# A change to a kernel

A Trainium2 kernel in raw Bass. Each change is traced through the code before it is run; then its result is given, and at the end why.

## The inputs

From the reference program:

~~~python
D_MODEL = 1024
BATCH = 1
SEQ = 512
DEPTH = 2
ROPE_THETA = 10000.0
QBLOCK = 128
NORM_EPS = 1e-6
NEG_INF = -1e30
MLA_HEADS = 8
MLA_Q_LORA = 384
MLA_KV_LORA = 256
MLA_NOPE = 64
MLA_ROPE = 32
MLA_V = 64
SWA_HEADS = 8
SWA_KV_HEADS = 2
SWA_HD = 64
SWA_WINDOW = 128
DIFF_HEADS = 4
DIFF_HD = 64
FOX_HEADS = 8
FOX_HD = 64
FORGET_BIAS_MEAN = 3.0
EVEN_WIDTH = MLA_HEADS * MLA_V + SWA_HEADS * SWA_HD
ODD_WIDTH = DIFF_HEADS * 2 * DIFF_HD + FOX_HEADS * FOX_HD
EVEN_SPLITS = [MLA_Q_LORA, MLA_KV_LORA, MLA_ROPE, SWA_HEADS * SWA_HD,
               SWA_KV_HEADS * SWA_HD, SWA_KV_HEADS * SWA_HD, EVEN_WIDTH]
ODD_SPLITS = [DIFF_HEADS * 2 * DIFF_HD, DIFF_HEADS * 2 * DIFF_HD, DIFF_HEADS * 2 * DIFF_HD,
              FOX_HEADS * FOX_HD, FOX_HEADS * FOX_HD, FOX_HEADS * FOX_HD, FOX_HEADS, ODD_WIDTH]
EVEN_IN = sum(EVEN_SPLITS)
ODD_IN = sum(ODD_SPLITS)
DEPTH_2 = 1
HEAD_DIM = D_MODEL // 16
NSA_HEADS = 6
NSA_KV_GROUPS = 2
CMP_BLOCK = 32
CMP_STRIDE = 16
def setup_inputs(seed=0):
    out = dict(first_inputs(seed))
    for name, value in second_inputs(seed + 1).items():
        if name != "x":
            out[name + "_2"] = value
    return out
def setup_inputs(seed=0):
    import zlib
    import numpy as np
    out = dict(_drawn_inputs(seed))
    spreads = {}
    factors = {'b_ada': 2.783,
     'g_pre': 4.689,
     'g_post': 5.957,
     'ev_q_norm': 8.0,
     'ev_kv_norm': 8.0,
     'ev_sinks': 8.0,
     'od_subln': 8.0,
     'cmp_pos_2': 8.0,
     'w_ck1_2': 4.346,
     'w_ck2_2': 4.326,
     'hg_norm_w_2': 5.814,
     'rel_bias_2': 4.435}
    for name, (base, spread) in spreads.items():
        noise = np.random.default_rng([zlib.crc32(name.encode()), seed]).standard_normal(out[name].shape)
        drawn = base * np.exp(spread * noise) if base else spread * noise
        out[name] = jnp.asarray(drawn.astype(out[name].dtype))
    for name, factor in factors.items():
        out[name] = (out[name] * factor).astype(out[name].dtype)
    return out
~~~

## The kernel

This version passes the check below. Parts that the changes do not touch are left out, as marked.

~~~python
from contextlib import ExitStack
import math
import numpy as np
import concourse.bass as bass
from concourse import mybir
F32 = mybir.dt.float32
ALU = mybir.AluOpType
ACT = mybir.ActivationFunctionType
AX = mybir.AxisListType
P = 128
D = 1024
S = 512
T = S // P
KT = D // P
# ... lines 15 to 17 left out
MN = 64
# ... lines 19 to 23 left out
CB, CS = 32, 16
NC = (S - CB) // CS + 1
SBH, HGH = 4, 6
ALPHA = 2 ** 0.25
LN_EPS = 1e-5
# ... lines 29 to 37 stand in the diff
    n = np.maximum(dist, 0)
    large = 16 + (np.log(np.maximum(n, 1).astype(np.float32) / np.float32(16))
                  / np.float32(math.log(128 / 16)) * np.float32(16)).astype(np.int32)
# ... lines 41 to 44 left out
def constants():
# ... lines 46 to 54 left out
    c["causal"] = np.concatenate([zero, np.where(k <= q, 0, NEG).astype(np.float32)], 1)
    c["strict"] = np.concatenate([zero, np.where(k < q, 0, NEG).astype(np.float32)], 1)
    c["window"] = np.concatenate([np.where(k > q, 0, NEG), np.where(k <= q, 0, NEG)], 1).astype(np.float32)
# ... lines 58 to 64 stand in the diff
    c["levels"] = np.concatenate(lev, 1).astype(np.float32)
    end = np.arange(NC) * CS + CB - 1
    ok = (np.arange(S)[:, None] >= end[None, :]).astype(np.float32)
# ... lines 68 to 70 left out
def finish_tile(L, i):
    return [("mT", L, i, 0), ("mT", L, i, 1), ("y", L, i, 0), ("y", L, i, 1)]
def next_input(L, i):
    return [("hT", L, i, 0), ("hT", L, i, 1)]
EARLY = 5
# ... lines 76 to 114 left out
def filler_schedule(L):
    names = [t for _, tiles in FILLERS[L] for t in tiles]
    counts, done = [], []
    for n, steps in SPREAD[L]:
        mine, names = names[:n], names[n:]
# ... lines 120 to 139 left out
    def transposes(name):
        jobs.extend((name, i) for i in range(T))
# ... lines 142 to 241 left out
            kept["gate", c[2]] = slots[c]
            kept["ada"] = turn % RING
    return slots
# ... lines 245 to 251 stand in the diff
def two_block_kernel(nc, A, C, out):
    jobs, chunks, chunk_end = pr_plan()
    prn = {name: n for n, name in enumerate(jobs)}
    beside = {t for L in range(3) for _, tiles in FILLERS[L] for t in tiles}
    beside |= {("gate0", 0, 0), ("gate1", 0, 0), ("gate1", 0, 1), ("nz", 0)}
    bank_of, nth, per_bank, turn = [], [], [0] * 8, [0, 0]
    for name in jobs:
        few = name in beside or name[0] in ("kbT", "st", "mE", "ye") or name[:2] in (("mT", 2), ("y", 2))
# ... lines 260 to 264 left out
    with ExitStack() as ctx:
# ... lines 266 to 269 left out
        def sem(name):
            return ctx.enter_context(nc.semaphore(name))
        PR = [bank(f"PR{i}") for i in range(2)]
        SCB = ctx.enter_context(nc.psum_tensor("SC", [P, 1024], F32))
        PTB = ctx.enter_context(nc.psum_tensor("PT", [P, 1024], F32))
        SC = [SCB[:, 0:512], SCB[:, 512:1024]]
        PT = [PTB[:, 0:512], PTB[:, 512:1024]]
        GB = [v[:, :].rearrange("p (r n) -> p r n", r=2) for v in (SCB, PTB)]
        OB = [bank(f"OB{i}") for i in range(2)]
# ... lines 279 to 281 left out
        hT = sb("hT", [P, KT, S])
        tok = sb("tok", [P, T, D])
# ... lines 284 to 287 left out
        d1 = sb("d1", [P, 512])
        d2 = sb("d2", [P, 512])
        d3 = sb("d3", [P, 512])
# ... lines 291 to 312 left out
        ss = sb("ss", [P, 8])
        rv = sb("rv", [P, 8])
        rr = sb("rr", [P, 8])
        rt = sb("rt", [P, 8])
        lamr = sb("lamr", [P, 4, 64])
        lam = sb("lam", [P, 8])
# ... lines 319 to 325 left out
        arena = sb("arena", [P, 17984])
# ... lines 327 to 344 left out
        a2 = carve([("nqT", (3, S), P), ("ksT", (S,), P), ("kwT", (S,), P), ("vs", (T, P), P),
                    ("vw", (T, P), P), ("B", (NSH, S), P), ("sbq", (2, S), P), ("sbk", (2, S), P),
                    ("sbv", (T, 256), P), ("hgt", (T * NSH * NC,), P), ("hq", (3, S), P),
                    ("key", (3, S), P), ("b", (3, S), P), ("hi", (T, 384), P),
# ... lines 349 to 351 left out
        kvC = {n: arena[:, o:o + 1024].rearrange("p (g t) -> p g t", g=NG)
               for n, o in (("k", 6656), ("v", 7680))}
        relrow = arena[0:NSH, 16384:17024]
        onehot_r = arena[0:33, 17024:17664]
# ... lines 356 to 372 stand in the diff
        levels = grow[:, 0:GW]
        lng = arena[:, 7680:8704]
        lnb = arena[:, 8704:9728]
# ... lines 376 to 381 left out
        bgate = arena[:, 13440:14464]
# ... lines 383 to 390 left out
        pr_free = [sem(f"pr_free{i}") for i in range(8)]
# ... lines 392 to 399 left out
        hg_in = sem("hg_in")
# ... lines 401 to 406 left out
        act_seq = sem("act_seq")
# ... lines 408 to 412 left out
        sq_s = sem("sq_s")
# ... lines 414 to 427 left out
        mean_s = sem("mean_s")
# ... lines 429 to 444 left out
        y_s = sem("y_s")
        ye_s = sem("ye_s")
        yr_s = sem("yr_s")
# ... lines 448 to 457 stand in the diff
        po_v = sem("po_v")
        po_e = sem("po_e")
        plan = [attention_plan(L) for L in range(3)]
        s_no, v_no, g_no, last_v = {}, {}, {}, {}
        s_units, v_units = [], []
        for L in range(3):
            for g, (kind, i, vus) in enumerate(plan[L]):
                for j, sus in enumerate(vus):
                    v_no[L, g, j] = len(v_units)
# ... lines 467 to 476 left out
        def steps(L):
            mine = [v for v, e in enumerate(v_units) if e[0] == L]
# ... lines 479 to 531 left out
        def take(eng, name):
            p = prn[name]
            eng.wait_ge(pr_done, p + 1)
            return JB[bank_of[p]]
        def drained(eng, name):
            p = prn[name]
            for b in range(8):
                got = [q for q in range(max(0, p - 15), p + 1) if bank_of[q] == b]
                if got:
                    eng.wait_ge(pr_free[b], nth[got[-1]])
        def banks_back(eng, name):
            for b in range(2, 8):
                last = [q for q in range(prn[name] + 1) if bank_of[q] == b][-1]
                eng.wait_ge(pr_free[b], nth[last])
        def freed(eng, name):
            p = prn[name]
            eng.wait_ge(pr_free[bank_of[p]], nth[p])
        def used(eng, name):
            eng.wait_ge(pr_done, prn[name] + 1)
# ... lines 551 to 602 left out
        def _(sp):
            for n, c in enumerate(chunks):
# ... lines 605 to 607 left out
                if c == ("w", "gate0", 0):
                    used(sp, ("ukv", T - 1, 1))
                    sp.dma_start(bgate, rows(A["b_ada"], D, 2 * D)).then_inc(row_in, 16)
                    sp.dma_start(gpost, rows(A["g_post"], D)).then_inc(row_in, 16)
                    drained(sp, ("relrow", 1))
                    sp.dma_start(one, relrow).then_inc(rel_out, 16)
                if c == ("ada", 1, 4):
                    drained(sp, ("adag", 0, 1))
                    sp.dma_start(bgate, rows(A["b_ada"], D, ADA + 2 * D)).then_inc(row_in, 16)
                    sp.dma_start(gpost, rows(A["g_post"], D, D)).then_inc(row_in, 16)
                for where, src in chunk_parts(c)[2]:
# ... lines 619 to 622 left out
                    sp.dma_start(dst, src).then_inc(w_in[slot[c]], 16)
                if c == ("w", "fk"):
                    sp.wait_ge(rel_out, 16)
                    sp.dma_start(scr, bass.AP(one.tensor, one.offset, [[640, NSH], [0, P], [1, 640]])).then_inc(rep_out, 16)
# ... lines 627 to 640 left out
        def _(pe):
            count = [0]
            def begin(name):
# ... lines 644 to 646 left out
                if nth[p] > 1:
                    pe.wait_ge(pr_free[bank_of[p]], nth[p] - 1)
# ... lines 649 to 660 left out
            def feature_major(name, W, c0, m=P):
                b = begin(name)
                contract(b[0:m, :], lambda k: W[:, k, c0:c0 + m], lambda k: hT[:, k, :], KT).then_inc(pr_done, 1)
            def transposes(name, srcs, m=P):
                b = begin(name)
                for j, s in enumerate(srcs):
                    tr = pe.transpose(b[0:m, j * P:j * P + P], s, ident[:, :])
                tr.then_inc(pr_done, 1)
# ... lines 669 to 681 left out
            def tile_matmuls(name):
# ... lines 683 to 700 left out
                if kind == "ye":
# ... lines 702 to 704 left out
                    W = weights(("wo", 2, h))
                    b = begin(name)
                    for k in range(EARLY):
                        mm = pe.matmul(b[:, :], tok[:, i, k * P:k * P + P], W[:, k, :], start=(k == 0), stop=(k == EARLY - 1))
                        if k == EARLY - 1:
                            mm.then_inc(pr_done, 1)
# ... lines 711 to 715 left out
                W = None if kind in ("adac", "adag") else weights(("wo", L, h) if kind == "y" else chunk_of[name])
                b = begin(name)
                if kind == "adac":
# ... lines 719 to 722 left out
                    mm.then_inc(pr_done, 1)
# ... lines 724 to 732 left out
                if kind == "adas":
                    w = P // STRIPS
                    for k in range(KT):
# ... lines 736 to 738 left out
                        if k == KT - 1:
                            mm.then_inc(pr_done, 1)
# ... lines 741 to 743 left out
                for k in range(KT):
# ... lines 745 to 753 left out
                    if k == KT - 1:
                        mm.then_inc(pr_done, 1)
# ... lines 756 to 759 left out
            def make_hT(upto=KT, first=0):
# ... lines 761 to 764 left out
                if upto == KT:
                    drained(pe, ("hT", 0, KT - 1))
            def attention(L):
                def values(v):
# ... lines 769 to 781 left out
                    mm.then_inc(pv_done, 1)
# ... lines 783 to 821 left out
            def output_tile(i):
                b = begin(("mT", 2, i, 0))
                for k in range(EARLY, KT):
                    if k == EARLY:
                        pe.wait_ge(hof, i + 1)
                    tr = pe.transpose(b[:, (k - EARLY) * P:(k - EARLY + 1) * P], tok[:, i, k * P:k * P + P], ident[:, :])
                    if k == KT - 1:
                        tr.then_inc(pr_done, 1)
                    yield
                freed(pe, ("mT", 2, i, 0))
                for h in range(2):
                    W = weights(("wo", 2, h))
                    b = begin(("y", 2, i, h))
                    for k in range(EARLY, KT):
                        mm = pe.matmul(b[:, :], hT[:, k, i * P:i * P + P], W[:, k, :], start=(k == EARLY), stop=(k == KT - 1))
                        if k == KT - 1:
                            mm.then_inc(pr_done, 1)
                        yield
            def last_tile(L):
                pe.wait_ge(ob_free, g_no[L, len(plan[L]) - 1] + 1)
                pe.wait_ge(masked, sum(e[0] <= L for e in s_units))
                for r in range(2):
                    pe.wait_ge(pt_ev[r], (sum(e[0] <= L for e in v_units) + 1 - r) // 2)
# ... lines 845 to 854 left out
            for c in range(4):
                if c == 3:
                    make_hT(upto=HT_FIRST)
                W = weights(("ada", 0, c))
                b = begin(("adas", 0, c))
                w = P // STRIPS
                for k in range(KT):
                    j = k % STRIPS
                    mm = pe.matmul(b[w * j:w * j + w, :], cond[:, k:k + 1].to_broadcast([P, w]), W[:, k, :],
                                   start=(k < STRIPS), stop=(k >= KT - STRIPS))
                mm.then_inc(pr_done, 1)
                freed(pe, ("adas", 0, c))
                b = begin(("adac", 0, c))
                for m in range(4):
                    mm = pe.matmul(b[:, m:m + 1], (d1, d2)[c % 2][:, m * P:m * P + P], pick[:, :],
                                   start=True, stop=True)
                mm.then_inc(pr_done, 1)
            make_hT(first=HT_FIRST)
            W = weights(("w", "cq"))
            for i in range(T):
                token_major(("cq", i), W, i, 0, 384)
            W = weights(("w", "ckv"))
# ... lines 877 to 891 left out
            for w, src, K, n, tr_name, tile in (("uq", a0["cqT"], 3, 384, "mqT", qtok),
                                                ("ukv", a0["ckvT"], 2, 512, "mkT", ktok)):
                W = weights(("w", w))
# ... lines 895 to 903 left out
            def roped(name, n, nt, tile):
                W = weights(("w", name[0]))
# ... lines 906 to 924 left out
            W = weights(("w", "dv"))
# ... lines 926 to 932 left out
            W = weights(("w", "kvc"))
# ... lines 934 to 943 left out
            W = weights(("w", "kw"))
# ... lines 945 to 947 left out
            W = weights(("w", "nq"))
            for m in range(3):
                feature_major(("nq", m), W, m * P)
            for n, name in (("k", "ckh"), ("v", "cvh")):
                W = weights(("w", f"c{n}1"))
# ... lines 953 to 969 left out
            for r in range(2):
                pe.wait_ge(pt_ev[r], (len(v_units) + 1 - r) // 2)
            for c in range(T):
# ... lines 973 to 998 stand in the diff
                    if m == 0:
                        if c >= 2:
                            pe.wait_ge(hof, c - 1)
# ... lines 1002 to 1010 stand in the diff
                                       a2["hi"][:, c, h * MN:h * MN + MN],
                                       start=(c == 0), stop=(c == 0 or r == 1))
                    mm.then_inc(ho_done, 1)
                beside_it = output_tile(c - 1) if c else (None for name in heads_ahead(T - 1) for _ in tile_matmuls(name))
# ... lines 1015 to 1029 left out
                if c < T - 1:
                    drained(pe, ("kbT", c))
                    b = begin(("st", c))
                    for m in range(3):
                        mm = pe.matmul(b[:, m * P:m * P + P], kbT[:, m * P:m * P + P],
                                       a2["hi"][:, c, m * P:m * P + P], start=True, stop=True)
                    mm.then_inc(pr_done, 1)
# ... lines 1037 to 1039 left out
        def _(act):
            seen = Ticks()
            def link(ins):
                n = seen.next("act_seq")
                ins.then_inc(act_seq, 1)
                act.wait_ge(act_seq, n)
            def give(ins, s, value):
                ins.then_inc(s, 1)
                act.wait_ge(s, value)
            def release(ins, name):
                p = prn[name]
                give(ins, pr_free[bank_of[p]], nth[p])
            def hear(s, key):
                act.wait_ge(s, seen.next(key))
            def say(ins, s, key):
                give(ins, s, seen.next(key))
            def copy(dst, src, scale=1.0):
                return act.activation(dst, src, ACT.Copy, scale=scale)
            def rsqrt(n=1):
                hear(rs_v, "rs_v")
                link(act.activation(rr[:, 0:n], rv[:, 0:n], ACT.Ln))
                say(act.activation(rr[:, 0:n], rr[:, 0:n], ACT.Exp, scale=-0.5), rs_e, "rs_e")
# ... lines 1062 to 1075 left out
            def hT_even():
                act.wait_ge(mod_s, 1)
                for k in range(0, KT, 2):
                    b = take(act, ("hT", 0, k))
                    release(act.activation(hT[:, k, :], b[:, :], ACT.Identity, scale=acol[:, k:k + 1],
                                           bias=modc[:, k:k + 1]), ("hT", 0, k))
            def input_half(L, i):
# ... lines 1083 to 1088 left out
                else:
                    for k in range(4):
                        ins = act.activation(hT[:, k, t], b[:, k * P:k * P + P], ACT.Identity, scale=acol[:, k:k + 1],
                                             bias=modc[:, k:k + 1])
# ... lines 1093 to 1155 left out
            def forget_tile(m):
                key, u = a2["key"][:, m, :], a2["b"][:, m, :]
# ... lines 1158 to 1167 left out
            def attention(L):
# ... lines 1169 to 1175 left out
                def close_behind(v):
                    if v >= 1 and v_units[v - 1][0] == L and last_v[L, v_units[v - 1][1]] == v - 1 \
                            and v_units[v - 1][3][0][0] == "dif":
                        rsqrt(DH)
                    for chain in chains:
                        next(chain, None)
                for r_, (v, (_, g, j, sus), new) in enumerate(steps(L)):
                    for s in new:
# ... lines 1184 to 1200 left out
                        give(act.activation(pb[:, s % NP, 0:n], zm[:, s % 2, 0:n], ACT.Exp,
                                            bias=nmax[:, row, c:c + 1], scale=-1.0,
                                            accum_out=rsum[:, row, c:c + 1]), p_done, s + 1)
                        if su[0] == "swa":
                            link(act.activation(esink[:, row, c:c + 1], sink[:, 0, c:c + 1], ACT.Exp,
                                                bias=nmax[:, row, c:c + 1]))
# ... lines 1207 to 1214 left out
                    give(copy(pts[0:r, v % 2, 0:w], PT[v % 2][0:r, 0:w]), pt_ev[v % 2], v // 2 + 1)
                    if r_ < len(schedule[L][1]):
                        for name in schedule[L][1][r_]:
# ... lines 1218 to 1220 left out
                    if L == 2 and r_ in HG_EARLY:
                        exponentials(HG_EARLY.index(r_))
                close_behind(v)
# ... lines 1224 to 1242 stand in the diff
                for chain in chains:
                    for _ in chain:
                        pass
# ... lines 1246 to 1249 left out
                say(act.activation(stage[:, 0:D], tok[:, i, :], ACT.Square, accum_out=ss[:, 0:1]), sq_s, "sq_s")
                rsqrt()
# ... lines 1252 to 1256 left out
            for src in (A["c"], A["b_ada"][0:1, 0:2 * D], A["b_ada"][1:2, 0:2 * D], A["g_pre"],
                        A["ev_q_norm"], A["ev_kv_norm"], A["cmp_pos_2"][0]):
                n = int(np.prod(src.shape)) // P
                act.dma_start(vrows[at:at + n, :], bass.AP(src.tensor, src.offset, [[P, n], [1, P]])).then_inc(v_in, 16)
# ... lines 1261 to 1271 left out
            act.dma_start(lamr[:, :, :], bass.AP(A["od_lambda"].tensor, 0, [[0, P], [64, 4], [1, 64]])).then_inc(c_in, 16)
# ... lines 1273 to 1281 left out
            for name, nk, dst, g in (("cqT", 3, a0["cqT"], qn), ("ckvT", 2, a0["ckvT"], kvn)):
                for i in range(T):
                    b = take(act, (name, i))
                    for k in range(nk):
                        ins = act.activation(dst[:, k, i * P:i * P + P], b[:, k * P:k * P + P], ACT.Copy,
                                             scale=g[:, k:k + 1])
# ... lines 1288 to 1338 left out
            act.dma_start(levels, C["levels"]).then_inc(hg_in, 16)
            act.dma_start(hgnorm, rows(A["hg_norm_w_2"], 384)).then_inc(hg_in, 16)
# ... lines 1341 to 1356 left out
            for m in range(3):
                b = take(act, ("nq", m))
                release(copy(a2["nqT"][:, m, :], b[:, :], MN ** -0.5), ("nq", m))
            for _ in range(2):
                hear(ge_b, "ge_b")
                say(act.activation(d2[:, 0:NG * NC], d2[:, 0:NG * NC], ACT.Exp,
                                   scale=-2.0 * math.sqrt(2.0 / math.pi)), ge_a, "ge_a")
            tile_done(("nz", 0))
            attention(2)
# ... lines 1366 to 1372 stand in the diff
                        used(act, ("st", c - 1))
                    release(copy(kbT, b[:, 0:384]), ("kbT", c))
                if c:
# ... lines 1376 to 1390 stand in the diff
                freed(act, ("y", 2, i, h))
                ins = act.activation(tok[:, i, w], ybuf2[:, i % 2, w], ACT.Copy, accum_out=ss[:, 4 + h:5 + h])
                if h == 0:
                    link(ins)
            say(ins, ln_q, "ln_q")
            hear(ln_m, "ln_m")
            say(act.activation(tok[:, i, :], ybuf2[:, i % 2, :], ACT.Square, bias=lam[:, 7:8], accum_out=ss[:, 4:5]),
                ln_q, "ln_q")
            rsqrt()
        @block.gpsimd
        def _(pool):
            seen = Ticks()
            def own(ins):
                n = seen.next("pool_own")
                ins.then_inc(pool_own, 1)
                pool.wait_ge(pool_own, n)
# ... lines 1407 to 1413 left out
            def tt(dst, a, b, op):
                return pool.tensor_tensor(dst, a, b, op)
            def halves(v, l, off, ref=False):
                h = 1 << l
                dims = [list(d) for d in v.ap]
# ... lines 1419 to 1446 stand in the diff
                if i == 0:
                    pool.wait_ge(ln_in, 32)
                yb = ybuf2[:, i % 2, :]
                own(tt(yb, yb, lng, ALU.mult))
                tt(x[:, i, :], yb, lnb, ALU.add).then_inc(x_s, 1)
                pool.wait_ge(x_s, 2 * T + i + 1)
            nsa = [g for g, e in enumerate(plan[2]) if e[0] != "sb"][-1]
# ... lines 1454 to 1456 left out
            differences(0)
            drained(pool, ("hq", 2))
            operands(0)
# ... lines 1460 to 1472 stand in the diff
            def link(ins):
                n = seen.next("dve_seq")
                ins.then_inc(dve_seq, 1)
                dve.wait_ge(dve_seq, n)
            def give(ins, s, value):
                ins.then_inc(s, 1)
                dve.wait_ge(s, value)
            def release(ins, name):
                p = prn[name]
                give(ins, pr_free[bank_of[p]], nth[p])
            def hear(s, key):
                dve.wait_ge(s, seen.next(key))
            def say(ins, s, key):
                give(ins, s, seen.next(key))
            def tt(dst, a, b, op):
                return dve.tensor_tensor(dst, a, b, op)
            def ts(dst, a, s1, op0, s2=None, op1=None):
                if op1 is None:
                    return dve.tensor_scalar(dst, a, s1, None, op0)
                return dve.tensor_scalar(dst, a, s1, s2, op0, op1)
            def stt(dst, a, s, b, op0, op1):
                return dve.scalar_tensor_tensor(out=dst, in0=a, scalar=s, in1=b, op0=op0, op1=op1)
            def rsqrt(src, n, width, eps):
                say(ts(rv[:, 0:n], src, 1.0 / width, ALU.mult, eps, ALU.add), rs_v, "rs_v")
                newton(n)
# ... lines 1498 to 1503 left out
            def square_sum(i):
                link(dve.tensor_tensor_reduce(out=tok[:, i, :], in0=x[:, i, :], in1=x[:, i, :], scale=1.0,
                                              scalar=0.0, op0=ALU.mult, op1=ALU.add,
                                              accum_out=lam_ss[:, i:i + 1]))
# ... lines 1508 to 1521 left out
            def residual_ahead(i, h):
                b, w = take(dve, ("ye", i, h)), slice(512 * h, 512 * h + 512)
                release(stt(x[:, i, w], x[:, i, w], ALPHA, b[:, :], ALU.mult, ALU.add), ("ye", i, h))
# ... lines 1525 to 1536 left out
            def chain_newton(c):
                hear(po_e, "po_e")
                link(tt(rt[:, c], rr[:, c], rr[:, c], ALU.mult))
                link(tt(rt[:, c], rt[:, c], rv[:, c], ALU.mult))
                link(ts(rt[:, c], rt[:, c], -0.5, ALU.mult, 1.5, ALU.add))
                link(tt(rr[:, c], rr[:, c], rt[:, c], ALU.mult))
            def residual_chain(L, i):
                c, yb = slice(6 + i % 2, 7 + i % 2), tok[:, i, :]
# ... lines 1545 to 1566 left out
            def modulation(L, c):
                b = take(dve, ("adac", L, c))
                if c == 0 and L:
                    drained(dve, ("hT", L - 1, KT - 1))
# ... lines 1571 to 1595 left out
            def sigmoid(name, c0, n):
# ... lines 1597 to 1599 left out
                say(ts(t[:, 0:n], b[:, c0:c0 + n], -SIG_CLAMP, ALU.max), sil_c, "sil_c")
                return b, t
            def silu(name, c0, n, dst):
                b, t = sigmoid(name, c0, n)
                late.append((name, dst, b[:, c0:c0 + n], t[:, 0:n]))
            def finish_gates():
# ... lines 1606 to 1611 stand in the diff
                if kind in ("gate0", "gate1"):
                    silu(name, 0, 512, tok[:, i, 512 * name[1]:512 * name[1] + 512])
# ... lines 1614 to 1667 left out
            def forget_tile(m):
                f, key, u, v = a2["hq"][:, m, :], a2["key"][:, m, :], a2["b"][:, m, :], a2["hgt"][:, 0:S]
# ... lines 1670 to 1690 left out
            def finish_group(L, g, part=0):
# ... lines 1692 to 1694 left out
                ob, row = OB[no % 2], no % 16
# ... lines 1696 to 1741 left out
            def attention(L):
# ... lines 1743 to 1753 left out
                def finish_weights(v, g, sus):
# ... lines 1755 to 1764 left out
                    if sus[-1][0] == "cmp":
                        dve.wait_ge(p_done, s + 1)
                        give(tt(pb[:, s % NP, 0:n], pb[:, s % NP, 0:n], a2["cmpok"][:, plan[L][g][1], 0:n], ALU.mult),
                             post, post_no[v] + 1)
                def close_behind(v):
                    if late_group:
                        finish_group(*late_group.pop(), part=1)
                    if v >= 1 and v_units[v - 1][0] == L and last_v[L, v_units[v - 1][1]] == v - 1:
                        finish_group(L, v_units[v - 1][1])
                    for chain in chains:
                        next(chain, None)
# ... lines 1776 to 1781 stand in the diff
                        row, c = g_no[L, sg] % 16, su[1]
                        if su[0] != "sb":
# ... lines 1784 to 1788 left out
                        if su[0] == "sb":
                            give(tt(z, SC[s % 2][:, 0:n], mask, ALU.add), masked, s + 1)
# ... lines 1791 to 1794 left out
                        give(dve.tensor_tensor_reduce(out=z, in0=SC[s % 2][:, 0:n], in1=mask, scale=-scale,
                                                      scalar=start, op0=ALU.add, op1=ALU.min,
                                                      accum_out=nmax[:, row, c:c + 1]), masked, s + 1)
                    if s_units[-1][0] == L and s_no[sus[-1]] + LOOK >= len(s_units) - 1:
                        stick_tail()
# ... lines 1800 to 1806 stand in the diff
                            tile_done(name)
                close_behind(v)
                finish_group(L, len(plan[L]) - 1)
            def last_tile(L):
                i = T - 1
                yb = tok[:, i, :]
# ... lines 1813 to 1853 left out
            for n in range(2):
                ins = dve.tensor_tensor_reduce(out=lamr[:, 2 * n, :], in0=lamr[:, 2 * n, :], in1=lamr[:, 2 * n + 1, :],
                                               scale=1.0, scalar=0.0, op0=ALU.mult, op1=ALU.add,
                                               accum_out=lam[:, n:n + 1])
# ... lines 1858 to 1934 left out
            def blocks(n):
                for g in range(NG):
                    src = kvC[n][:, g, 0:S]
                    src = bass.AP(src.tensor, src.offset, [list(src.ap[0]), [2, 16], [CS, NC]])
# ... lines 1939 to 1951 left out
            for name, dst in (("ckh", a2["hk"]), ("cvh", a2["hv"])):
# ... lines 1953 to 1961 left out
                release(tt(dst, d1[:, 0:n], d2[:, 0:n], ALU.mult), (name,))
# ... lines 1963 to 1969 left out
            finish_gates()
            attention(2)
# ... lines 1972 to 2044 stand in the diff
            hear(ln_q, "ln_q")
            say(ts(lam[:, 7:8], ss[:, 4:5], ss[:, 5:6], ALU.add, -1.0 / D, ALU.mult), ln_m, "ln_m")
            dve.wait_ge(ln_in, 32)
            link(stt(x[:, i, :], ybuf2[:, i % 2, :], lam[:, 7:8], lng, ALU.add, ALU.mult))
            hear(ln_q, "ln_q")
            rsqrt(ss[:, 4:5], 1, D, LN_EPS)
            for h in range(2):
                w = slice(512 * h, 512 * h + 512)
                give(stt(x[:, i, w], x[:, i, w], rr[:, 0:1], lnb[:, w], ALU.mult, ALU.add), out_s, h + 1)
# ... lines 2054 to 2062 left out
def widen(v, n):
    return bass.AP(v.tensor, v.offset, [list(d) for d in v.ap] + [[0, n]])
# ... lines 2065 to 2092 left out
~~~

## The check

Each version is built for the chip and then run in the instruction-level simulator with its race detector on. The run must end, and the outputs must be finite and agree with the reference within bounds. A version can fail by a data race, a semaphore race, a deadlock, NaN or inf, wrong values, a read of memory that it has not written, or a refusal by the build. The simulator fills memory that was never written with NaN and refuses most reads of bytes that still belong to an earlier tile.

## Change 1, to the kernel above

~~~diff
--- before.py
+++ after.py
@@ -29,9 +29,9 @@
 LOG_FLOOR = float(np.log(np.float32(1e-30)))
 CLAMP = 80.0
 NLEV = 7
-HB = 64
+HB = 32
 HP = 3
-GW = NLEV * HB
+GW = 6 * HB
 ADA = 3 * D
 def bucket_onehots():
     dist = np.arange(-511, 513)
@@ -58,7 +58,7 @@
     c["ident"] = np.eye(P, dtype=np.float32)
     lev = []
     s, t = np.arange(P)[:, None] % HB, np.arange(HB)[None, :]
-    for l in range(NLEV - 1):
+    for l in range(GW // HB - 1):
         h = 1 << l
         lev.append((s // (2 * h) == t // (2 * h)) & (s % (2 * h) < h) & (t % (2 * h) >= h))
     lev.append(s == t)
@@ -245,7 +245,7 @@
 WCOLS = KT * 512
 SIG_CLAMP = 44.0
 NP = 4
-HG_EARLY = (78, 84)
+HG_EARLY = (75, 82)
 LOOK = 2
 _CONSTS = ["cos_head", "sin_head", "cos_lat", "sin_lat", "causal", "strict", "window", "ident",
            "levels", "cmp_ok", "onehot_r"]
@@ -356,17 +356,19 @@
         tbl = arena[0:33, 17664:17664 + NSH]
         blk = {"k": stage[:, 0:992].rearrange("p (c n) -> p c n", c=16),
                "v": stage[:, 1024:1024 + 992].rearrange("p (c n) -> p c n", c=16)}
-        Y = [arena[:, o:o + NLEV * 384].rearrange("p (l m t) -> p l m t", l=NLEV, m=3)
-             for o in (0, 2688)]
         slot = ring_slots(chunks)
         spare = ring[:, slot["w", "hi"], :]
-        qb = [v.rearrange("p (m t) -> p m t", m=3) for v in (arena[:, 5376:5760], spare[:, 2048:2432])]
-        kb = [v.rearrange("p (m t) -> p m t", m=3) for v in (arena[:, 5760:6144], spare[:, 2432:2816])]
+        YF = [[arena[:, 0:2688]], [arena[:, 2688:5376]],
+              [hT[:, 0:5, :].rearrange("p k s -> p (k s)")[:, 0:2304], d3[:, 0:384]]]
+        Y = [[part[:, 384 * l:384 * l + 384].rearrange("p (m t) -> p m t", m=3)
+              for part in parts for l in range(part.shape[1] // 384)] for parts in YF]
+        qb = [v.rearrange("p (m t) -> p m t", m=3) for v in (arena[:, 5376:5760], spare[:, 2048:2432], spare[:, 3328:3712])]
+        kb = [v.rearrange("p (m t) -> p m t", m=3) for v in (arena[:, 5760:6144], spare[:, 2432:2816], spare[:, 3712:4096])]
         att_all = spare[:, 2816:3328]
         att = [att_all[:, 256 * n:256 * n + 256].rearrange("p (r t) -> p r t", r=2) for n in range(2)]
         ybuf2 = spare[:, 0:2048].rearrange("p (b n) -> p b n", b=2)
         kbT = arena[:, 6144:6528]
-        dec = [arena[:, 6528 + 4 * r:6531 + 4 * r] for r in range(2)]
+        dec = [arena[:, 6528 + 4 * r:6531 + 4 * r] for r in range(3)]
         state = arena[:, 6656:7040].rearrange("p (m e) -> p m e", m=3)
         hgnorm = arena[:, 17600:17984]
         gm = stage[:, 0:2 * GW].rearrange("p (r n) -> p r n", r=2)
@@ -448,10 +450,13 @@
         g_done = sem("g_done")
         gm_s = sem("gm_s")
         gs_s = sem("gs_s")
+        gc_s = sem("gc_s")
         ho_done = sem("ho_done")
         hof = sem("hof")
         st_s = sem("st_s")
         ln_s = sem("ln_s")
+        ln_f = sem("ln_f")
+        ho_sq = sem("ho_sq")
         ln_q = sem("ln_q")
         ln_m = sem("ln_m")
         out_s = sem("out_s")
@@ -973,26 +978,32 @@
                 t = slice(c * P, c * P + P)
                 pe.wait_ge(yr_s, c + 1)
                 if c < T - 1:
-                    transposes(("kbT", c), [kb[c % 2][:, m, :] for m in range(3)])
+                    transposes(("kbT", c), [kb[c % 3][:, m, :] for m in range(3)])
                 def level_products(m):
                     n = c * HP + m
+                    G, y = GB[n % 2], Y[c % 3]
                     if n >= 2:
                         pe.wait_ge(gm_s, n - 1)
-                    for l in range(NLEV):
-                        for j in range(2):
-                            u = slice(HB * j, HB * j + HB)
-                            for r in range(2):
-                                q = slice(MN * r, MN * r + MN)
-                                if l < NLEV - 1:
-                                    a = b_ = Y[c % 2][q, l, m, u]
+                        pe.wait_ge(gc_s, n - 1)
+                    halves = [slice(MN * r, MN * r + MN) for r in range(2)]
+                    for l in range(GW // HB):
+                        for b in range(P // HB):
+                            u = slice(HB * b, HB * b + HB)
+                            for r, q in enumerate(halves):
+                                if l < GW // HB - 1:
+                                    k_, q_ = y[l][q, m, u], y[l][q, m, u]
                                 else:
-                                    w = slice(c * P + HB * j, c * P + HB * j + HB)
-                                    a, b_ = a2["key"][q, m, w], a2["hq"][q, m, w]
-                                pe.matmul(GB[n % 2][u, r, HB * l:HB * l + HB], a, b_, start=True, stop=True)
-                    for r in range(2):
-                        q = slice(MN * r, MN * r + MN)
-                        mm = pe.matmul(GB[n % 2][0:HB, r, GW:GW + HB], Y[c % 2][q, NLEV - 1, m, 0:HB],
-                                       Y[c % 2][q, NLEV - 1, m, HB:P], start=True, stop=True)
+                                    w = slice(c * P + HB * b, c * P + HB * b + HB)
+                                    k_, q_ = a2["key"][q, m, w], a2["hq"][q, m, w]
+                                pe.matmul(G[u, r, HB * l:HB * l + HB], k_, q_, start=True, stop=True)
+                    for j in range(2):
+                        for r, q in enumerate(halves):
+                            u = slice(64 * j, 64 * j + HB)
+                            pe.matmul(G[u, r, GW:GW + HB], y[5][q, m, u], y[5][q, m, 64 * j + HB:64 * j + 64],
+                                      start=True, stop=True)
+                    for r, q in enumerate(halves):
+                        mm = pe.matmul(G[0:64, r, GW + HB:GW + HB + 64], y[6][q, m, 0:64], y[6][q, m, 64:P],
+                                       start=True, stop=True)
                     mm.then_inc(g_done, 1)
                 def outputs(m):
                     n = c * HP + m
@@ -1002,9 +1013,10 @@
                         if c > 0:
                             drained(pe, ("st", c - 1))
                     if c > 0:
-                        pe.matmul(OB[c % 2][:, m * P:m * P + P], qb[c % 2][:, m, :], state[:, m, :],
+                        pe.matmul(OB[c % 2][:, m * P:m * P + P], qb[c % 3][:, m, :], state[:, m, :],
                                   start=True, stop=False)
                     pe.wait_ge(gs_s, n + 1)
+                    pe.wait_ge(gc_s, n + 1)
                     for r in range(2):
                         h = 2 * m + r
                         mm = pe.matmul(OB[c % 2][:, h * MN:h * MN + MN], att[n % 2][:, r, :],
@@ -1224,19 +1236,38 @@
             def exponentials(c):
                 t = slice(c * P, c * P + P)
                 act.wait_ge(y_s, c + 1)
-                link(act.activation(Y[c % 2], Y[c % 2], ACT.Exp))
-                link(act.activation(kb[c % 2], kb[c % 2], ACT.Exp))
-                link(act.activation(qb[c % 2], a2["b"][:, :, t], ACT.Exp))
-                if c >= 2:
-                    act.wait_ge(pr_free[bank_of[prn["st", c - 2]]], nth[prn["st", c - 2]])
-                give(act.activation(dec[c % 2], a2["b"][:, :, c * P + P - 1:c * P + P], ACT.Exp), ye_s, c + 1)
-            def output_tile(i):
+                for part in YF[c % 3]:
+                    link(act.activation(part, part, ACT.Exp))
+                link(act.activation(kb[c % 3], kb[c % 3], ACT.Exp))
+                link(act.activation(qb[c % 3], a2["b"][:, :, t], ACT.Exp))
+                if c >= 3:
+                    act.wait_ge(pr_free[bank_of[prn["st", c - 3]]], nth[prn["st", c - 3]])
+                give(act.activation(dec[c % 3], a2["b"][:, :, c * P + P - 1:c * P + P], ACT.Exp), ye_s, c + 1)
+            def cross_blocks(c, m):
+                n = c * HP + m
+                G, w = GB[n % 2], att[n % 2]
+                act.wait_ge(g_done, n + 1)
+                if n >= 2:
+                    act.wait_ge(ho_done, n - 1)
+                for j in range(2):
+                    u = slice(64 * j, 64 * j + HB)
+                    link(copy(w[u, :, 64 * j + HB:64 * j + 64], G[u, :, GW:GW + HB]))
+                give(copy(w[0:64, :, 64:P], G[0:64, :, GW + HB:GW + HB + 64]), gc_s, n + 1)
+            def norm_sum(i):
                 drained(act, ("y", 2, i, 1))
+                say(act.activation(tok[:, i, :], ybuf2[:, i % 2, :], ACT.Copy, accum_out=ss[:, 0:1]), sq_s, "sq_s")
+            def norm_square(i):
+                hear(mean_s, "mean_s")
+                say(act.activation(tok[:, i, :], ybuf2[:, i % 2, :], ACT.Square, bias=lam[:, 7:8], accum_out=ss[:, 0:1]),
+                    sq_s, "sq_s")
+            def norm_factor():
+                hear(po_v, "po_v")
+                link(act.activation(rr[:, 7:8], rv[:, 7:8], ACT.Ln))
+                say(act.activation(rr[:, 7:8], rr[:, 7:8], ACT.Exp, scale=-0.5), po_e, "po_e")
+            def norm_scale(i):
+                hear(ln_f, "ln_f")
                 yb = ybuf2[:, i % 2, :]
-                say(act.activation(tok[:, i, :], yb, ACT.Copy, accum_out=ss[:, 0:1]), sq_s, "sq_s")
-                hear(mean_s, "mean_s")
-                say(act.activation(tok[:, i, :], yb, ACT.Square, bias=lam[:, 7:8], accum_out=ss[:, 0:1]), sq_s, "sq_s")
-                rsqrt()
+                give(act.activation(yb, yb, ACT.Identity, scale=rr[:, 7:8], bias=lam[:, 7:8]), ln_s, i + 1)
             def last_tile(L):
                 i = T - 1
                 mixed_half(L, i)
@@ -1366,7 +1397,8 @@
             act.wait_ge(ob_free, g_no[2, len(plan[2]) - 1] + 1)
             act.dma_start(lng, rows(A["ln_g_2"], D)).then_inc(ln_in, 16)
             act.dma_start(lnb, rows(A["ln_b_2"], D)).then_inc(ln_in, 16)
-            for c in range(T + 1):
+            exponentials(2)
+            for c in range(T):
                 if c < T - 1:
                     b = take(act, ("kbT", c))
                     if c:
@@ -1376,15 +1408,32 @@
                     b = take(act, ("mT", 2, c - 1, 0))
                     release(copy(hT[:, EARLY:KT, (c - 1) * P:c * P],
                                  b[:, 0:384].rearrange("p (j t) -> p j t", j=KT - EARLY)), ("mT", 2, c - 1, 0))
-                else:
+                cross_blocks(c, 0)
+                if c >= 2:
+                    norm_sum(c - 2)
+                cross_blocks(c, 1)
+                if c == 0:
                     for g in range(2):
                         mixed_ahead(T - 1, g)
-                if 1 <= c < T - 1:
-                    exponentials(c + 1)
                 if c >= 2:
-                    output_tile(c - 2)
-                if c < T:
-                    rsqrt(HGH)
+                    norm_square(c - 2)
+                if c == 2:
+                    exponentials(3)
+                cross_blocks(c, 2)
+                if c >= 2:
+                    norm_factor()
+                act.wait_ge(ho_done, HP * (c + 1))
+                give(act.activation(d2[:, 0:384], OB[c % 2][:, 0:384], ACT.Square), ho_sq, c + 1)
+                rsqrt(HGH)
+                if c >= 2:
+                    norm_scale(c - 2)
+            b = take(act, ("mT", 2, T - 1, 0))
+            release(copy(hT[:, EARLY:KT, (T - 1) * P:T * P],
+                         b[:, 0:384].rearrange("p (j t) -> p j t", j=KT - EARLY)), ("mT", 2, T - 1, 0))
+            norm_sum(T - 2)
+            norm_square(T - 2)
+            norm_factor()
+            norm_scale(T - 2)
             i = T - 1
             for h in range(2):
                 w = slice(512 * h, 512 * h + 512)
@@ -1419,28 +1468,28 @@
                 return bass.AP(v.tensor, v.offset + off, [dims[0], dims[1], [2 * h, P // (2 * h)], [0 if ref else 1, h]])
             def differences(c):
                 bc = a2["b"][:, :, c * P:c * P + P]
-                if c >= 2:
-                    pool.wait_ge(g_done, HP * (c - 1))
-                    pool.wait_ge(ho_done, HP * (c - 1))
+                if c >= 3:
+                    pool.wait_ge(g_done, HP * (c - 2))
+                    pool.wait_ge(ho_done, HP * (c - 2))
                 for l in range(NLEV):
                     h = 1 << l
-                    yl = Y[c % 2][:, l, :, :]
+                    yl = Y[c % 3][l]
                     ref = halves(bc, l, h - 1, True)
                     own(tt(halves(yl, l, 0), ref, halves(bc, l, 0), ALU.subtract))
                     own(tt(halves(yl, l, h), halves(bc, l, h), ref, ALU.subtract))
                 last = a2["b"][:, :, c * P + P - 1]
-                tt(kb[c % 2], widen(last, P), bc, ALU.subtract).then_inc(y_s, 1)
+                tt(kb[c % 3], widen(last, P), bc, ALU.subtract).then_inc(y_s, 1)
                 pool.wait_ge(y_s, c + 1)
             def operands(c):
                 t = slice(c * P, c * P + P)
                 pool.wait_ge(ye_s, c + 1)
                 for l in range(NLEV):
                     h = 1 << l
-                    yl = Y[c % 2][:, l, :, :]
+                    yl = Y[c % 3][l]
                     own(tt(halves(yl, l, 0), halves(yl, l, 0), halves(a2["key"][:, :, t], l, 0), ALU.mult))
                     own(tt(halves(yl, l, h), halves(yl, l, h), halves(a2["hq"][:, :, t], l, h), ALU.mult))
-                own(tt(kb[c % 2], kb[c % 2], a2["key"][:, :, t], ALU.mult))
-                tt(qb[c % 2], qb[c % 2], a2["hq"][:, :, t], ALU.mult).then_inc(yr_s, 1)
+                own(tt(kb[c % 3], kb[c % 3], a2["key"][:, :, t], ALU.mult))
+                tt(qb[c % 3], qb[c % 3], a2["hq"][:, :, t], ALU.mult).then_inc(yr_s, 1)
                 pool.wait_ge(yr_s, c + 1)
             def output_tile(i):
                 pool.wait_ge(ln_s, i + 1)
@@ -1460,13 +1509,11 @@
             used(pool, ("hi", T - 1))
             differences(1)
             operands(1)
-            for c in range(T + 1):
-                if c + 2 < T:
-                    differences(c + 2)
-                if c + 2 < T:
-                    operands(c + 2)
-                if 1 <= c < T:
-                    output_tile(c - 1)
+            for c in range(2, T):
+                differences(c)
+                operands(c)
+            for i in range(T - 1):
+                output_tile(i)
         @block.vector
         def _(dve):
             seen = Ticks()
@@ -1606,6 +1653,9 @@
                 for name, dst, z, t in late:
                     hear(sil_s, "sil_s")
                     release(tt(dst, z, t, ALU.mult), name)
+                    if name[0] == "hz":
+                        dve.wait_ge(hg_in, 32)
+                        link(tt(dst, dst, hgnorm, ALU.mult))
                 late.clear()
             def tile_done(name):
                 kind, i = name[0], name[-1]
@@ -1776,6 +1826,9 @@
                 for r_, (v, (_, g, j, sus), new) in enumerate(steps(L)):
                     if r_:
                         finish_weights(v, g, sus)
+                    stick_end = r_ > 1 and v_units[v - 2][3][0][0] == "sb"
+                    if stick_end:
+                        close_behind(v - 1)
                     for s in new:
                         _, sg, su, _ = s_units[s]
                         _, _, mask, scale, n = score_operands(su)
@@ -1800,7 +1853,7 @@
                     if r_ == 0:
                         finish_weights(v, g, sus)
                     finish_gates()
-                    if r_:
+                    if r_ and not stick_end:
                         close_behind(v - 1)
                     if r_ < len(schedule[L][1]):
                         for name in schedule[L][1][r_]:
@@ -1972,73 +2025,79 @@
             dve.wait_ge(hg_in, 32)
             link(dve.memset(state, 0.0))
             used(dve, ("hi", T - 1))
-            link(dve.memset(att_all.rearrange("p (n t) -> p n t", n=4)[HB:P, :, 0:HB], 0.0))
-            def output_tile(i):
-                yb = ybuf2[:, i % 2, :]
+            link(dve.memset(att_all, 0.0))
+            def norm_mean():
                 hear(sq_s, "sq_s")
                 say(ts(lam[:, 7:8], ss[:, 0:1], -1.0 / D, ALU.mult), mean_s, "mean_s")
+            def norm_variance():
                 hear(sq_s, "sq_s")
-                rsqrt(ss[:, 0:1], 1, D, LN_EPS)
-                give(ts(yb, yb, lam[:, 7:8], ALU.add, rr[:, 0:1], ALU.mult), ln_s, i + 1)
+                say(ts(rv[:, 7:8], ss[:, 0:1], 1.0 / D, ALU.mult, LN_EPS, ALU.add), po_v, "po_v")
+            def norm_factor():
+                chain_newton(slice(7, 8))
+                say(tt(lam[:, 7:8], lam[:, 7:8], rr[:, 7:8], ALU.mult), ln_f, "ln_f")
             def residual_half(i, h):
                 w = slice(512 * h, 512 * h + 512)
                 if i >= 2 and h == 0:
                     dve.wait_ge(x_s, 2 * T + i - 1)
                 b = take(dve, ("y", 2, i, h))
                 release(tt(ybuf2[:, i % 2, w], x[:, i, w], b[:, :], ALU.add), ("y", 2, i, h))
+            def level_sums(n):
+                G, w = GB[n % 2], att[n % 2]
+                dve.wait_ge(g_done, n + 1)
+                if n >= 2:
+                    dve.wait_ge(ho_done, n - 1)
+                give(tt(gm, G[:, :, 0:GW], bass.AP(levels.tensor, levels.offset, [list(levels.ap[0]), [0, 2], [1, GW]]),
+                        ALU.mult), gm_s, n + 1)
+                link(tt(gm[:, :, 0:3 * HB], gm[:, :, 0:3 * HB], gm[:, :, 3 * HB:6 * HB], ALU.add))
+                link(tt(gm[:, :, 0:HB], gm[:, :, 0:HB], gm[:, :, HB:2 * HB], ALU.add))
+                for b in range(P // HB):
+                    u = slice(HB * b, HB * b + HB)
+                    ins = tt(w[u, :, u], gm[u, :, 0:HB], gm[u, :, 2 * HB:3 * HB], ALU.add)
+                    if b < P // HB - 1:
+                        link(ins)
+                give(ins, gs_s, n + 1)
+            residual_ahead(2, 1)
             for c in range(T):
-                for m in range(HP):
-                    n = c * HP + m
-                    G, w = GB[n % 2], att[n % 2]
-                    dve.wait_ge(g_done, n + 1)
-                    if n >= 2:
-                        dve.wait_ge(ho_done, n - 1)
-                    link(tt(gm, G[:, :, 0:GW], bass.AP(levels.tensor, levels.offset, [list(levels.ap[0]), [0, 2], [1, GW]]),
-                            ALU.mult))
-                    give(dve.tensor_copy(w[0:HB, :, HB:P], G[0:HB, :, GW:GW + HB]), gm_s, n + 1)
-                    link(tt(gm[:, :, 0:3 * HB], gm[:, :, 0:3 * HB], gm[:, :, 3 * HB:6 * HB], ALU.add))
-                    link(tt(gm[:, :, 0:HB], gm[:, :, 0:HB], gm[:, :, HB:2 * HB], ALU.add))
-                    link(tt(gm[:, :, 2 * HB:3 * HB], gm[:, :, 2 * HB:3 * HB], gm[:, :, 6 * HB:7 * HB], ALU.add))
-                    link(tt(w[0:HB, :, 0:HB], gm[0:HB, :, 0:HB], gm[0:HB, :, 2 * HB:3 * HB], ALU.add))
-                    give(tt(w[HB:P, :, HB:P], gm[HB:P, :, 0:HB], gm[HB:P, :, 2 * HB:3 * HB], ALU.add), gs_s, n + 1)
-                    if c == 0 and m == 0:
-                        residual_ahead(2, 1)
+                level_sums(c * HP)
                 if c >= 2:
-                    output_tile(c - 2)
+                    norm_mean()
+                level_sums(c * HP + 1)
+                if c >= 2:
+                    norm_variance()
+                level_sums(c * HP + 2)
+                if c >= 2:
+                    norm_factor()
                 if c:
                     residual_half(c - 1, 0)
                 else:
                     for h in range(2):
                         residual_ahead(T - 1, h)
-                dve.wait_ge(ho_done, HP * (c + 1))
                 ob = OB[c % 2]
-                link(dve.tensor_copy(d1[:, 0:384], ob[:, 0:384]))
-                link(tt(d2[:, 0:384], d1[:, 0:384], d1[:, 0:384], ALU.mult))
+                o = d1[:, 0:384].rearrange("p (h d) -> p h d", h=HGH)
+                dve.wait_ge(ho_sq, c + 1)
                 link(dve.tensor_reduce(fr[:, 0:HGH], d2[:, 0:384].rearrange("p (h d) -> p h d", h=HGH), AX.X, ALU.add))
                 rsqrt(fr[:, 0:HGH], HGH, MN, EPS)
-                o = d1[:, 0:384].rearrange("p (h d) -> p h d", h=HGH)
-                link(tt(o, o, widen(rr[:, 0:HGH], MN), ALU.mult))
-                link(tt(d1[:, 0:384], d1[:, 0:384], hgnorm, ALU.mult))
+                link(tt(o, ob[:, 0:384].rearrange("p (h d) -> p h d", h=HGH), widen(rr[:, 0:HGH], MN), ALU.mult))
                 dst = tok[:, c, 640:1024]
                 give(tt(dst, dst, d1[:, 0:384], ALU.mult), hof, c + 1)
                 if c:
                     residual_half(c - 1, 1)
                 if c < T - 1:
-                    b = take(dve, ("st", c))
-                    for m in range(3):
-                        for r in range(2):
-                            q = slice(MN * r, MN * r + MN)
-                            src = b[q, m * P + MN * r:m * P + MN * r + MN]
-                            dst = state[q, m, MN * r:MN * r + MN]
-                            if c == 0:
-                                ins = dve.tensor_copy(dst, src)
-                            else:
-                                ins = stt(dst, dst, dec[c % 2][q, m:m + 1], src,
-                                          ALU.mult, ALU.add)
-                            if (m, r) != (2, 1):
-                                link(ins)
+                    b = take(dve, ("st", c))[:, 0:384].rearrange("p (m e) -> p m e", m=3)
+                    for r in range(2):
+                        q = slice(MN * r, MN * r + MN)
+                        mine = state[q, :, q]
+                        if c == 0:
+                            ins = dve.tensor_copy(mine, b[q, :, q])
+                        else:
+                            link(tt(mine, mine, widen(dec[c % 3][q, 0:3], MN), ALU.mult))
+                            ins = tt(mine, mine, b[q, :, q], ALU.add)
+                        if r == 0:
+                            link(ins)
                     release(ins, ("st", c))
-            output_tile(T - 2)
+            norm_mean()
+            norm_variance()
+            norm_factor()
             residual_half(T - 1, 0)
             residual_half(T - 1, 1)
             i = T - 1
~~~

### Trace

1. Hunks in order.
- HB 64→32, GW=6·32=192, with `levels` built from five masks plus the diagonal.
- HG_EARLY moves to (75, 82).
- `YF`/`Y` get a third set in `hT[:,0:5]` and `d3`; `qb`, `kb`, `dec` become three deep.
- New semaphores gc_s, ln_f and ho_sq.
- PE: 32-wide level products, cross products at columns 192 to 287 of G, extra gc_s waits.
- ACT: `exponentials` modulo 3, `cross_blocks`, the split norm, OB squares into `d2`, a reordered tail loop.
- Pool: modulo 3, with output tiles after all operands.
- DVE: hgnorm folded into `hz`, `stick_end`, full memset of `att_all`, `level_sums`, new norm steps, a state update over all three m at once.

2. Are the shapes consistent? `levels` holds 5·32+32=192 columns, equal to GW. The products write G[u, r, 32l:32l+32] for l=0..5, with u starting at 0, 32, 64, 96. Cross products for j=0,1 go to partitions 0:32 and 64:96, columns 192:224; the last goes to partitions 0:64, columns 224:288. All lie in one 512-column bank per r. Row half r=0 uses bank 0 of the pair and r=1 bank 1, so two row tiles never share a bank. The folding adds blocks 0+3, 1+4, 2+5, then 0+1, then 0+2: all six. Closed.

3. Do the third buffers fit? `spare[:, 3328:3712]` and `[3712:4096]` end at WCOLS=4096; `att_all` ends at 3328. `dec[2]` is arena 6536:6539, below 6656. Y[2] has 2304/384=6 levels in hT plus one in d3. PE's tail reads hT only for `range(EARLY, KT)`, that is k≥5, and Y[2] lies in k<5. Pool passes `used(pool, ("hi", T - 1))` before `differences(2)`. Whether a later job reads hT[0:5], or late attention uses d3, lies in left-out lines; no finding rests on it.

4. Reuse at c=3: Pool waits g_done and ho_done ≥3, so chunk 0's Y, kb and qb reads are over. ACT waits for st(0)'s release before rewriting dec[0]. Closed.

5. Can the norm handshake hang? At c=2: norm_sum(0) raises sq_s, DVE norm_mean raises mean_s, norm_square raises sq_s, norm_variance raises po_v, ACT norm_factor raises po_e, DVE raises ln_f, norm_scale raises ln_s=1. The two program orders match, with level_sums(3c+1) and cross_blocks(c,1) between on each side. `exponentials(3)` waits y_s≥4, which needs only ye_s≥3 and the g_done/ho_done counts of chunk 0. residual_half(2,0) needs x_s≥2T+1 from output_tile(0), after ln_s=1. lam[:,7:8] is overwritten by norm_mean only after the next sq_s, which follows norm_scale on ACT. Closed.

6. ACT takes mT(c-1) before cross_blocks(c,0), and PE's outputs(c,0) need gc_s. Whether PE issues the three transposes first depends on left-out lines 1015 to 1029. The same holds for mixed_ahead before cross_blocks(0,2). Not decided. `stick_end` moves only the point of `close_behind(v - 1)`; PE's attention lines are also left out.

7. OB and d2: ACT squares OB[c%2] after ho_done≥3(c+1); DVE reads OB only after ho_sq≥c+1. The next write of d2 on ACT follows `rsqrt(HGH)`, which hears rs_v after DVE's reduce. Closed.

8. G's readers: `level_sums(n)` waits g_done≥n+1 and reads G[:, :, 0:192] on VectorE. `cross_blocks(c, m)` waits for the same count and reads G[u, :, 192:224] and G[0:64, :, 224:288] on ScalarE. Both touch the same two banks and partitions, and neither waits for the other. The Trainium skill's PSUM page says that ScalarE and VectorE on one bank × quadrant collide even for two reads at disjoint columns. The old code gave both reads to DVE. This is a bank conflict on the chip; whether the detector counts two reads is not shown.

9. Writers of `att`. The new DVE line `link(dve.memset(att_all, 0.0))` covers both buffers, all partitions and all columns. ACT now writes w[u, :, 64j+32:64j+64] and w[0:64, :, 64:P], inside that memset. For n=0 and n=1 `cross_blocks` has only `act.wait_ge(g_done, n + 1)`; the ho_done wait starts at n=2. Does g_done≥1 imply the memset is done?

10. Chain back from g_done=1. level_products(0) has no gm_s or gc_s wait (n<2). Before it PE waits yr_s≥1 (Pool, operands(0), fed by exponentials(0) during attention) and kbT(0)'s bank. ACT's own earlier waits are ob_free for the last group (inside DVE's attention(2), before the memset), kbT(0), and y_s≥3 for `exponentials(2)` (Pool). The memset itself increments only dve_seq, which DVE uses for its own `link`.

11. Could a left-out PE wait need a DVE increment made after the memset? The only DVE release after it and before a g_done wait is `residual_ahead(2, 1)`, freeing ye(2,1)'s bank. In the old code that call came after m=0 of c=0, so DVE waited g_done≥1 before making it. That code passes, so PE reaches g_done=1 without that release; in the old order DVE raised nothing but dve_seq between the memset and that wait. PE's waits there are not changed by the diff except for n≥2. No path therefore leads from the memset to g_done=1.

12. The old memset covered only `[HB:P, :, 0:HB]`, and the other att writes were DVE's own, ordered by `link`. The move of the off-diagonal copies to ACT removes that order, and the widened memset now covers them. If DVE lags, the memset erases cross blocks already copied; on any timing the two writes are unordered.

13. The remaining DVE changes are sound as printed: `state[q, :, q]` with `widen(dec[c % 3][q, 0:3], MN)` is [64,3,64] against b[q, :, q], with one PSUM input per instruction. The hgnorm product is kept, behind hg_in≥32.

14. Ranking: the unordered DVE memset and ACT copies into att[0] and att[1] hold on every schedule; the ACT/DVE reads of G's banks point to the same class. Possible hangs rest on unseen lines. The forecast is a data race on `att_all` at n=0.

Verdict before the run: it fails with a data race (chance of passing: 9 in 100).

### Result

The version failed with a data race.

~~~text
PsumBankConflict: PSUM bank conflict (core 0): Activation READ(SC) and the earlier DVE READ(SC) both use PSUM bank 2, partitions 0-31, and nothing orders them: the earlier instruction is DVE instruction #1247 and engine Activation is only synchronized with DVE instructions through #1243.
Prior Instruction I-11300 : DVE TensorTensor wait:S[g_done]>=1 out=[dt.float32@stage_set:[[3072, 128], [1, 384]]] in=[dt.float32@SC_set:[[1024, 128], [512, 2], [1, 192]], dt.float32@grow_set:[[1024, 128], [0, 2], [1, 192]]] op=AluOpType.mult  update:S[gm_s]++1
Current Instruction I-7930 : ACT Activation wait:S[g_done]>=1 out=[dt.float32@ring_set+6944:[[12288, 32], [128, 2], [1, 32]]] in=[dt.float32@SC_set+192:[[1024, 32], [512, 2], [1, 32]], 0, 1, 0] func=ActivationFunctionType.Copy  update:S[act_seq]++1
~~~

## Trying a fix

Step 8 found this fault: the Current Instruction is `cross_blocks` reading SC_set+192, and the Prior one is `level_sums` reading 192 columns from SC_set, both behind g_done>=1. Activation knows DVE only through #1243, not #1247. The repair can supply a wait on `gm_s`, which also orders the memset of step 10.

~~~diff
--- before.py
+++ after.py
@@ -1248,4 +1248,5 @@
                 G, w = GB[n % 2], att[n % 2]
                 act.wait_ge(g_done, n + 1)
+                act.wait_ge(gm_s, n + 1)
                 if n >= 2:
                     act.wait_ge(ho_done, n - 1)
~~~

`gm_s` reaches n+1 when DVE's only read of G for n is complete, and PE rewrites that pair only after both `gm_s` and `gc_s`. DVE's memset precedes the first increment, so the copies into `att` follow it. DVE needs nothing from `cross_blocks(c, m)` before that increment, so no printed cycle appears. The main risk is a later fault in the new norm steps, the third buffers or left-out PE lines that this stop hid. Chance of passing: 77 in 100.

The patched version passed the check.

The run confirms that one wait on `gm_s` lets the version pass; whether the memset alone would have been reported stays open, and the patched version was not run on a chip. It cures the fault. It gives up the overlap of `cross_blocks` with the level read of the same n, which the shared banks forbid. The waits on `g_done` and `ho_done` kept in `cross_blocks` are now implied. No other printed place needs mending.

## Why change 1 failed

Two reads by different engines need an order when they share a PSUM bank and quadrant, even at disjoint columns. The rule comes from the message and from the Trainium skill's PSUM page, which gives wrong data and status 1004 as the result.

Before the change, `dve.tensor_copy(w[0:HB, :, HB:P], ...)` kept both reads on DVE, behind a `link`. A chip would be harmed where the two reads overlap in time (this kernel on a chip: not run).

The trace in hindsight. Step 8 found the reported pair; its open doubt, "whether the detector counts two reads is not shown", is settled: it does.

Step 14's "The forecast is a data race on `att_all` at n=0" named another pair first; the report is two reads of SC, also at n=0.

The memset race of steps 9 to 12 is not the pair in the message, but its numbers support it: counted back from #1247, past `residual_ahead(2, 1)`, the memset of `att_all` is DVE #1245, after #1243. The patched version does not have it, since the memset's `link` completes before DVE's first `gm_s` increment.

Steps 3 and 6 left questions to left-out lines; the patched version, which leaves those parts alone, shows no fault there in the simulator.

To carry over. When a change moves one of two PSUM reads from VectorE to ScalarE, check that a semaphore orders the two by bank and quadrant, since waiting for the same matmul orders neither, even at disjoint columns.
